# A change to a kernel

A Trainium2 kernel in raw Bass. Each change is traced through the code before it is run; then its result is given, and at the end why.

## The inputs

From the reference program:

~~~python
D_MODEL = 1024
BATCH = 1
SEQ = 512
DEPTH = 1
N_MEM = 256
GM_GROUPS = 4
GM_DIM = 128
GM_CHUNK = 128
GM_WIDTH = GM_GROUPS * GM_DIM
DN_HEADS = 4
DN_DK = 128
DN_DV = 128
DN_CHUNK = 64
CONV_W = 4
DN_QK = DN_HEADS * DN_DK
DN_V = DN_HEADS * DN_DV
MIX_WIDTH = GM_WIDTH + DN_V
D_FF = 4 * D_MODEL
XA_HEADS = 4
XA_DIM = D_MODEL // XA_HEADS
EPS = 1e-6
IN_SIZES = (GM_WIDTH, GM_WIDTH, DN_QK, DN_QK, DN_V, DN_V, DN_HEADS, DN_HEADS)
D_IN = 2 * GM_WIDTH + 2 * DN_QK + 2 * DN_V + 2 * DN_HEADS
CONV_WIDTH = D_MODEL
CONV_K = 3
HEAD_DIM = 64
N_Q_HEADS = 8
N_KV_HEADS = 2
GQA_GROUP = N_Q_HEADS // N_KV_HEADS
WINDOW = 128
BLOCK = WINDOW
ROPE_THETA = 10000.0
Q_WIDTH = N_Q_HEADS * HEAD_DIM
KV_WIDTH = N_KV_HEADS * HEAD_DIM
D_FF_2 = 2816
FFN_CONV_K = 3
EPS_2 = 1e-5
IN_SIZES_2 = (CONV_WIDTH, CONV_WIDTH, CONV_WIDTH, Q_WIDTH, KV_WIDTH, KV_WIDTH, D_MODEL, D_MODEL)
IN_WIDTH = sum(IN_SIZES_2)
IN_SPLITS = tuple(int(c) for c in np.cumsum(IN_SIZES_2)[:-1])
def setup_inputs(seed=0):
    out = dict(first_inputs(seed))
    for name, value in second_inputs(seed + 1).items():
        if name != "x":
            out[name + "_2"] = value
    return out
def setup_inputs(seed=0):
    import zlib
    import numpy as np
    out = dict(_drawn_inputs(seed))
    spreads = {}
    factors = {'gm_ln_g': 7.479,
     'gm_ln_b': 6.807,
     'gm_bs': 5.257,
     'dn_onorm': 5.26,
     'norm_xa': 8.0,
     'norm_mem': 8.0,
     'norm_mix_w_2': 2.923,
     'b_attn_out_2': 43.984,
     'sinks_2': 51.584,
     'norm_ffn_w_2': 13.571,
     'ffn_conv_b_2': 18.792,
     'norm_final_w_2': 8.255,
     'norm_ffn': 7.991,
     'b_in_2': 3.647}
    for name, (base, spread) in spreads.items():
        noise = np.random.default_rng([zlib.crc32(name.encode()), seed]).standard_normal(out[name].shape)
        drawn = base * np.exp(spread * noise) if base else spread * noise
        out[name] = __import__('jax').numpy.asarray(drawn.astype(out[name].dtype))
    for name, factor in factors.items():
        out[name] = (out[name] * factor).astype(out[name].dtype)
    return out
~~~

## The kernel

This version passes the check below. Parts that the changes do not touch are left out, as marked.

~~~python
from contextlib import ExitStack
import numpy as np
import concourse.bass as bass
from concourse import mybir
F32 = mybir.dt.float32
F32R = mybir.dt.float32r
I32 = mybir.dt.int32
ALU = mybir.AluOpType
ACT = mybir.ActivationFunctionType
AXIS_X = mybir.AxisListType.X
P = 128
D = 1024
KT = D // P
S = 512
NC = S // P
M = 256
MC = M // P
H = 4
XD = D // H
XT = XD // P
FF = 4 * D
FT = FF // P
F2T = 2816 // P
TAPS1, TAPS2 = 4, 3
PAD = TAPS1 - 1
EPS, EPS_2 = 1e-6, 1e-5
QH, KVH, HD = 8, 2, 64
QT = QH * HD // P
MASKED = -1e30
FFN_PARTS = [(k, min(k + KT, FT)) for k in range(0, FT, KT)]
# ... lines 31 to 36 stand in the diff
def weight_order():
    out = []
    def add(name, n, k0=0, k1=KT):
        out.append((name, n, k0, k1))
    for h in range(H):
        for part in range(3):
            add("qkv", part * H + h)
            if h == part == 0:
                add("logits", 0)
    for n in range(H):
        add("gu", n)
        add("gv", n)
# ... lines 49 to 81 left out
WEIGHTS = weight_order()
N_PROJ = len(WEIGHTS)
PROJ = {(name, n, k0): j for j, (name, n, k0, k1) in enumerate(WEIGHTS)}
COLUMNS = {}
# ... lines 86 to 94 left out
ROWS = {}
for _name, _n in (("gm_bs", H * P), ("a_log", H), ("dt_bias", H)):
    ROWS[_name] = (sum(n for _, n in ROWS.values()), _n)
N_ROWS = sum(n for _, n in ROWS.values())
LEVELS = P.bit_length() - 1
EYE, ONES, UPPER, BOUND, ROTATE, BAND = 0, 1, 2, 3, 4, 5
LEVEL0 = 7
N_MATRICES = LEVEL0 + LEVELS
# ... lines 103 to 106 left out
    before = np.where(i > j, 0.0, MASKED)
# ... lines 108 to 117 left out
        if (i + 1) * filler_steps // main_steps > i * filler_steps // main_steps:
            next(filler, None)
    for _ in filler:
        pass
def schedule():
    out, done, split = [], set(), [0]
    def add(kind, n=0):
        out.append((kind, n))
    def split_ahead(j):
        while split[0] < min(j + LEAD + 1, N_PROJ) and (split[0] < SLOTS or split[0] - SLOTS in done):
            add("split", split[0])
            split[0] += 1
# ... lines 130 to 135 stand in the diff
            done.add(j)
    def first_split(j):
        add("split", j)
        split[0] = j + 1
    aside, convolved, normed_heads = [], [], []
    def halves_and_aside(name, n):
        project(name, n, kb=KT // 2)
        while convolved:
            add("shape", convolved.pop(0))
        if aside:
            aside.pop(0)()
        yield
        project(name, n, ka=KT // 2)
# ... lines 149 to 237 left out
            yield
        add("b", (B_MIX, 2 * H - 1))
    def memory_keys_and_values():
        for t in range(KT):
            add("stage", (A_MEMORY, t))
        yield
        for n in range(KT):
            project("xa_wk", n)
            add("mem_k", n)
            yield
        for n in range(KT):
            project("xa_wv", n)
# ... lines 250 to 263 stand in the diff
    add("root", A_INPUT)
    next(filler)
    add("row", A_INPUT)
    for part in (logits, logits, query, key):
        next(part)
    while convolved:
        add("shape", convolved.pop(0))
    for part in (filler, logits, filler, logits):
        next(part)
    in_flight, waiting = [], list(range(H))
    while waiting or in_flight:
        next(filler, None)
# ... lines 276 to 324 left out
    for n in range(LEAD):
        project("xa_wo", n, ka=KT - XT)
# ... lines 327 to 432 left out
        self.handle, self.before, self.total = handle, {}, 0
# ... lines 434 to 436 left out
    def at(self, n=0, i=None):
        base, count = self.before[n]
        i = count if i is None else i
        assert 1 <= i <= count
        return self, base + i
class Landing:
    def __init__(self, handle):
        self.handle = handle
    def at(self, times=1):
        return self, 16 * times
# ... lines 447 to 449 left out
    def wait_ge(self, signal, value):
        if value > self.seen.get(signal, 0):
            self.seen[signal] = value
            self.engine.wait_ge(signal.handle, value)
class Turns:
    def __init__(self, size, table):
        self.slot, self.before = {}, {}
        held, last, at = [None] * size, [None] * size, 0
        for kind, n in SCHEDULE:
            for act, name in table(kind, n):
                if act == "+":
                    while held[at % size] is not None:
                        at += 1
                        assert at < 10**6
                    s = at % size
# ... lines 465 to 556 left out
    if kind in ("row", "rates", "decays", "mix_bias", "sums", "mix", "decay", "turn", "out", "mem_v_turn", "rotate",
                "value", "scores", "turn_probs", "attended"):
# ... lines 559 to 586 left out
        return [("+", (kind, n))]
    if kind == "b" and n[0] == B_CROSS:
        return [("-", ("attend_out", n[1]))]
    return []
TEMPS, SQUARES, SIDES = Turns(5, temp_turns), Turns(2, square_turns), Turns(4, side_turns)
def over_tokens(ap, n):
    return ap.unsqueeze(1).broadcast_to([ap.shape[0], n, ap.shape[1]])
def along(ap, n):
    return ap.unsqueeze(2).broadcast_to([ap.shape[0], ap.shape[1], n])
def chunked(ap):
    return ap.rearrange("p (c d) -> p c d", c=NC)
def heads(ap):
# ... lines 599 to 605 stand in the diff
            return (stack or base).enter_context(nc.sbuf_tensor(name, shape, dtype))
        def semaphore(name):
            return base.enter_context(nc.semaphore(name))
        def signal(name, kind, per=1):
            return Signal(semaphore(name), kind, per if callable(per) else lambda n: per)
# ... lines 611 to 616 stand in the diff
        a_lo = sbuf("a_lo", [P, KT, S], F32R)
        columns = sbuf("columns", [P, N_COLUMNS])
        sinks = sbuf("sinks", [P, QH])
        matrices = sbuf("matrices", [P, N_MATRICES, P])
        rstd = sbuf("rstd", [P, S])
        square_sum = sbuf("square_sum", [P, S])
        squares = [sbuf(f"square{i}", [P, S]) for i in range(2)]
        narrow = sbuf("narrow", [P, 16, H * NC])
# ... lines 625 to 631 stand in the diff
        delta = ExitStack()
        qk_t = sbuf("qk_t", [P, H, NC, P], stack=delta)
        y_a = sbuf("y_a", [P, H, S], stack=delta)
        qkv = sbuf("qkv", [P, 3 * H, S], stack=delta)
        k_dec = sbuf("k_dec", [P, H, NC, P], stack=delta)
        inv = [sbuf(f"inv{i}", [P, NC, P], stack=delta) for i in range(2)]
        inv_t = [sbuf(f"inv_t{i}", [P, NC, P], stack=delta) for i in range(2)]
        level_y = [sbuf(f"level_y{i}", [P, NC, P], stack=delta) for i in range(2)]
        strict_t = [sbuf(f"strict_t{i}", [P, NC, P], stack=delta) for i in range(2)]
        level_b = [[sbuf(f"level_b{i}{j}", [P, NC, P], stack=delta) for j in range(2)] for i in range(2)]
        gate = sbuf("gate", [P, H, S], stack=delta)
        rows = sbuf("rows", [P, N_ROWS], stack=delta)
        ws = sbuf("ws", [P, H, P], stack=delta)
# ... lines 645 to 648 left out
        mem_x = sbuf("mem_x", [P, KT, M], stack=delta)
# ... lines 650 to 683 left out
        eye, ones, upper, bound, rotate = (matrices[:, i, :] for i in (EYE, ONES, UPPER, BOUND, ROTATE))
        band = matrices[:, BAND:BAND + 2, :].rearrange("p a k -> p (a k)")
        (BETA, A_IN, NEG_ABS, SOFT, G, CUM, TOTAL, CUM_EXP, K_SCALE, TOTAL_EXP, B_CUM, RATE) = (
            small[:, i, :] for i in range(12))
        def column(name, n=0):
            at, size = COLUMNS[name]
            assert n < size
            return columns[:, at + n:at + n + 1]
        def row(name, a=0, b=None):
            at, size = ROWS[name]
            return rows[:, at + a:at + (size if b is None else b)]
# ... lines 695 to 700 left out
        def temp_wide(name, n=0):
            return wide[TEMPS.slot[name, n]]
        def square(name, n):
            return squares[SQUARES.slot[name, n]][:, :]
        def side(name, n=0):
            return banks[BANKS + SIDES.slot[name, n]][:, :]
        def root_of(g):
            return narrow[:, g, :]
        def unit_root(h):
            return narrow[:, 7 + h, :]
        OUT_ROOT, ROOT_TWO, ROOT_BOTH = (narrow[:, i, :] for i in (11, 12, 13))
        columns_landed, first_matrices_landed, consts_landed, mem_landed, pos_landed, out_landed, x_landed = (
# ... lines 713 to 720 stand in the diff
        square_pool = signal("square_pool", "square", lambda n: int(n[1] > 0 and n[0] != A_FINAL))
        square_dve = signal("square_dve", "square", lambda n: int(n[1] > 0 and n[0] == A_FINAL))
        square2_act = signal("square2_act", "square2")
        square2_pool = signal("square2_pool", "square2", lambda n: int(n > 0))
        root_pe = signal("root_pe", "root", lambda n: 2 if n == A_SECOND else 1)
        root_dve = signal("root_dve", "root", lambda n: 4 if n == A_SECOND else 1)
        root_pool = signal("root_pool", "root", lambda n: 3 if n == A_SECOND else 1)
        row_pe = signal("row_pe", "row", lambda n: 2 if n == A_SECOND else 1)
        row_act = signal("row_act", "row", lambda n: 2 if n == A_SECOND else int(n != A_FINAL))
        conv_dve, conv_act = signal("conv_dve", "conv", 2 + TAPS1 - 1), signal("conv_act", "conv")
        shape_act = signal("shape_act", "shape", lambda n: 2 if n < 2 * H else 1)
        logits_dve = signal("logits_dve", "logits")
# ... lines 733 to 799 left out
        mm_from = {j: ka for j, ka, kb in PLACE["mm"] if kb == WEIGHTS[j][3]}
# ... lines 801 to 811 left out
        def full(name, n, k0=0):
            return banks[PROJ[name, n, k0] % BANKS][:, :]
# ... lines 814 to 816 left out
        def stage_source(g, t):
            if g == A_INPUT:
                return x0[:, t, :], column("norm_mix", t), x_tile_landed[t].at()
            if g == A_MEMORY:
                return mem_x[:, t, :], column("norm_mem", t), mem_landed.at()
# ... lines 822 to 922 left out
        def tensor_program(pe):
            q = Waits(pe)
            def column_sums(to, what, last_signal):
                for c in range(to.shape[1]):
                    t = pe.matmul(to[:, c:c + 1], what[:, chunk(c)], ones[:, 0:1], start=True, stop=True)
                if last_signal is not None:
                    t.then_inc(last_signal.handle, 1)
            def spread(to, columns_of, last_signal):
                for c in range(to.shape[1] // P):
                    t = pe.matmul(to[:, chunk(c)], columns_of[:, c:c + 1].broadcast_to([P, P]), eye, start=True, stop=True)
                t.then_inc(last_signal.handle, 1)
            def wait_side(name, n=0):
# ... lines 935 to 948 stand in the diff
                        if name in OPERAND:
                            g = OPERAND[name]
                            hi, lo = (m_hi[:, k, :], m_lo[:, k, :]) if g == A_MEMORY else (a_hi[:, k, :], a_lo[:, k, :])
                            q.wait_ge(*stage_act.at((g, k)))
                            q.wait_ge(*stage_dve.at((g, k)))
                        else:
                            g = b_generation(name, k0)
                            t = k - k0
                            hi, lo = b_hi[:, b_slot(g, t), :], b_lo[:, b_slot(g, t), :]
                            q.wait_ge(*b_act.at((g, t)))
                            if g == B_MIX and t < H:
# ... lines 960 to 963 left out
                        pe.matmul(to, w_hi[:, slot, at], hi, start=k == k0, stop=False)
                        pe.matmul(to, w_hi[:, slot, at], lo, start=False, stop=False)
                        t = pe.matmul(to, w_lo[:, slot, at], hi, start=False, stop=k == k1 - 1)
                    if kb == k1:
                        t.then_inc(mm_pe.handle, 1)
                elif kind == "root":
                    q.wait_ge(*first_matrices_landed.at())
# ... lines 971 to 988 left out
                elif kind == "rates":
                    logits = side("rates")[:, 0:NC * 2 * H].rearrange("p (c n) -> p c n", c=NC)
                    q.wait_ge(*logits_dve.at())
                    q.wait_ge(*first_matrices_landed.at())
                    wait_side("rates")
                    for c in range(NC):
                        t = pe.transpose(logits[:, c, :], temp("logits")[0:2 * H, chunk(c)], matrices[0:2 * H, EYE, 0:2 * H])
# ... lines 996 to 1002 left out
                elif kind == "mix_bias":
                    q.wait_ge(*ws_pool.at())
                    wait_side("mix_bias")
                    pe.matmul(side("mix_bias"), ones, ws[:, :, :].rearrange("p h t -> p (h t)"), start=True, stop=True
# ... lines 1007 to 1018 left out
                elif kind == "statistics":
# ... lines 1020 to 1022 left out
                    for c in range(NC):
                        t = pe.transpose(bank[:, chunk(c)], temp("v", n)[:, chunk(c)], eye)
                    t.then_inc(statistics_pe.handle, 1)
                elif kind == "mix":
# ... lines 1027 to 1030 left out
                    for c in range(NC):
                        t = pe.matmul(bank[:, chunk(c)], temp("normed", n)[:, chunk(c)], ws[:, n, :], start=True, stop=True)
                    t.then_inc(mix_pe.handle, 1)
                elif kind == "decay":
# ... lines 1035 to 1037 left out
                    for c in range(NC):
                        col = n * NC + c
                        t = pe.matmul(bank[:, chunk(c)], G[:, col:col + 1].broadcast_to([P, P]), upper, start=True, stop=True)
                    t.then_inc(decay_pe.handle, 1)
                elif kind == "strict":
# ... lines 1043 to 1047 left out
                    for c in range(NC):
                        pe.matmul(kk_bank[:, chunk(c)], kh[:, c, :], kh[:, c, :], start=True, stop=True)
                        t = pe.matmul(qk_bank[:, chunk(c)], kh[:, c, :], qh[:, c, :], start=True, stop=True)
# ... lines 1051 to 1053 left out
                    for c in range(NC):
                        col = n * NC + c
                        t = pe.matmul(beta_bank[:, chunk(c)], BETA[:, col:col + 1].broadcast_to([P, P]), eye, start=True, stop=True)
                    t.then_inc(strict_pe.handle, 1)
                elif kind == "turn":
# ... lines 1059 to 1061 left out
                    for c in range(NC):
                        t = pe.transpose(bank[:, chunk(c)], inv_t[n % 2][:, c, :], eye)
                    t.then_inc(turn_pe.handle, 1)
                elif kind == "level_y":
# ... lines 1066 to 1074 left out
                    for c in range(NC):
                        t = pe.matmul(bank[:, chunk(c)], b[:, c, :], x[:, c, :], start=True, stop=True)
                    t.then_inc(level_y_pe.handle, 1)
                    if level == LEVELS - 1:
# ... lines 1079 to 1082 left out
                        for c in range(NC):
                            pe.transpose(side("k_turn", h)[:, chunk(c)], kh[:, c, :], eye)
                            t = pe.transpose(side("v_turn", h)[:, chunk(c)], vh[:, c, :], eye)
                        t.then_inc(level_y_pe.handle, 1)
                elif kind == "level_x":
# ... lines 1088 to 1092 left out
                    for c in range(NC):
                        t = pe.matmul(side("xt", n)[:, chunk(c)], y[:, c, :], x_t[:, c, :], start=True, stop=True)
                    t.then_inc(level_x_pe.handle, 1)
                    if level < LEVELS - 1:
                        wait_side("x", n)
                        for c in range(NC):
                            t = pe.matmul(side("x", n)[:, chunk(c)], x_t[:, c, :], y[:, c, :], start=True, stop=True)
                        t.then_inc(level_x_pe.handle, 1)
                elif kind == "solve":
# ... lines 1102 to 1106 left out
                    for c in range(NC):
                        pe.matmul(side("w", n)[:, chunk(c)], kb_t[:, c, :], x_t[:, c, :], start=True, stop=True)
                        t = pe.matmul(side("u", n)[:, chunk(c)], x_t[:, c, :], vb_t[:, c, :], start=True, stop=True)
# ... lines 1110 to 1142 left out
                elif kind == "mem_v_turn":
                    q.wait_ge(*mem_v_dve.at(n))
                    wait_side("mem_v_turn", n)
                    for c in range(MC):
                        t = pe.transpose(side("mem_v_turn", n)[:, chunk(c)], temp("mem_v", n)[:, chunk(c)], eye)
                    t.then_inc(mem_v_turn_pe.handle, 1)
                elif kind == "attend":
                    q.wait_ge(*query_dve.at((n + 1) * XT - 1))
                    q.wait_ge(*mem_k_dve.at(KT - 1))
                    for c in range(NC):
# ... lines 1153 to 1155 left out
                        for k in range(XT):
                            t = pe.matmul(bank[:, c % 2 * M:(c % 2 + 1) * M], xa_q[:, n * XT + k, chunk(c)], mem_k[:, n * XT + k, :],
# ... lines 1158 to 1160 left out
                elif kind == "attend_turn":
                    q.wait_ge(*attend_dve.at(n))
                    for c in range(MC):
                        bank = side("attend_turn", (n, c))
                        wait_side("attend_turn", (n, c))
                        for s in range(NC):
                            t = pe.transpose(bank[:, chunk(s)], probs[n % 2][:, s, chunk(c)], eye)
                        t.then_inc(attend_turn_pe.handle, 1)
                elif kind == "attend_out":
# ... lines 1170 to 1172 left out
                    for c in range(MC):
                        t = pe.matmul(side("attend_out", n), mem_v[:, c, chunk(n)], probs_t[:, c, :], start=c == 0, stop=c == MC - 1)
                    t.then_inc(attend_out_pe.handle, 1)
                elif kind == "rotate":
                    to = q2[:, n, :] if n < QT else k2[:, :]
                    q.wait_ge(*leave_q_act.at(n))
                    q.wait_ge(*consts_landed.at(4))
                    wait_side("rotate", n)
                    pe.matmul(side("rotate", n), rotate, to, start=True, stop=True).then_inc(rotate_pe.handle, 1)
                elif kind == "value":
                    q.wait_ge(*value_act.at(0, 1))
                    wait_side("value")
                    for c in range(NC):
                        t = pe.transpose(side("value")[:, chunk(c)], temp("value")[:, chunk(c)], eye)
                    t.then_inc(value_pe.handle, 1)
                elif kind == "scores":
# ... lines 1189 to 1192 left out
                    for i in range(2):
                        t = pe.matmul(b[:, i, :], q2[part, 2 * pair + i, chunk(block)], k2[part, (block + 1) * P - width:(block + 1) * P],
                                      start=True, stop=True)
                    t.then_inc(scores_pe.handle, 1)
                elif kind == "turn_probs":
# ... lines 1198 to 1202 left out
                    for a in range(halves):
                        for i in range(2):
                            t = pe.transpose(b[:, a, i, :], s[:, i, chunk(a)], eye)
                    t.then_inc(turn_probs_pe.handle, 1)
                elif kind == "attended":
                    block, g, pair, halves, width, part = window(n * QT // 2)
                    bank = side("attended", n)
                    q.wait_ge(*turn_probs_act.at(n * (QT // 2) + QT // 2 - 1))
                    q.wait_ge(*value_act.at(0, 2))
                    wait_side("attended", n)
                    for a in range(halves):
                        t = pe.matmul(bank[part, :], v2[:, block - halves + 1 + a, part],
                                      probs2_t[:, a, :, :].rearrange("p h q -> p (h q)"), start=a == 0, stop=a == halves - 1)
# ... lines 1216 to 1232 stand in the diff
                    q.wait_ge(*ready)
                    if g != A_INPUT:
                        q.wait_ge(*multiplied(*a_free(g)))
                    if g == A_SECOND:
                        q.wait_ge(*gain_dve.at())
                    hi = m_hi[:, t, :] if g == A_MEMORY else a_hi[:, t, :]
                    act.activation(hi, x, ACT.Copy, scale=gain).then_inc(stage_act.handle, 1)
                elif kind == "square":
                    g, t = n
                    x, gain, ready = stage_source(g, t)
                    q.wait_ge(*ready)
                    if t:
# ... lines 1245 to 1266 left out
                elif kind == "row" and n != A_FINAL:
                    q.wait_ge(*row_pe.at(n, 1))
                    if n == A_MEMORY:
                        act.activation(mem_rstd[:, :], side("row", n)[:, 0:M], ACT.Copy).then_inc(row_act.handle, 1)
                    else:
                        if n != A_INPUT:
                            q.wait_ge(*rstd_used(n))
                        act.activation(rstd[:, :], side("row", n), ACT.Copy).then_inc(row_act.handle, 1)
                    if n == A_SECOND:
                        q.wait_ge(*row_pe.at(n, 2))
                        act.activation(rstd1[:, :], side("row1"), ACT.Copy).then_inc(row_act.handle, 1)
                elif kind == "conv":
# ... lines 1279 to 1282 left out
                    act.activation(temp("acc", n), temp("buf", n), ACT.Copy, scale=column("dn_conv", (TAPS1 - 1) * 3 * H + n)
# ... lines 1284 to 1293 left out
                elif kind == "rates":
# ... lines 1295 to 1299 left out
                    q.wait_ge(*consts_landed.at(4))
# ... lines 1301 to 1327 left out
                elif kind == "level_y":
# ... lines 1329 to 1332 left out
                    act.activation(level_y[h % 2][:, :, :], chunked(side("level_y", n)), ACT.Copy).then_inc(level_y_act.handle, 1)
                elif kind == "solve":
                    kh, vh = (chunked(qkv[:, i * H + n, :]) for i in (1, 2))
                    q.wait_ge(*solve_pe.at(n))
                    act.activation(kh, chunked(side("w", n)), ACT.Copy).then_inc(solve_act.handle, 1)
                    act.activation(vh, chunked(side("u", n)), ACT.Copy).then_inc(solve_act.handle, 1)
                elif kind == "state":
                    q.wait_ge(*state_pe.at(n))
                    act.activation(qk_t[:, :, n, :], heads(side("o", n)), ACT.Copy).then_inc(state_act.handle, 1)
# ... lines 1342 to 1350 left out
                elif kind == "b":
# ... lines 1352 to 1358 left out
                    act.activation(b_hi[:, b_slot(g, i), :], x, ACT.Copy).then_inc(b_act.handle, 1)
                elif kind == "mem_v_turn":
                    q.wait_ge(*mem_v_turn_pe.at(n))
                    act.activation(mem_v[:, :, chunk(n)], side("mem_v_turn", n)[:, 0:M].rearrange("p (c d) -> p c d", c=MC),
                                   ACT.Copy).then_inc(mem_v_turn_act.handle, 1)
                elif kind == "reload":
# ... lines 1365 to 1367 left out
                    for t in range(KT):
                        act.dma_start(xs[:, t, :], x_in[t]).then_inc(x_landed.handle, 16)
# ... lines 1370 to 1378 left out
                elif kind == "attend_turn":
                    for c in range(MC):
# ... lines 1381 to 1383 left out
                        act.activation(probs_t[:, c, :], side("attend_turn", (n, c)), ACT.Copy).then_inc(attend_turn_act.handle, 1)
                elif kind == "tables":
# ... lines 1386 to 1388 left out
                    act.dma_start(temp("angle").bitcast(I32), positions_in.partition_broadcast(P)).then_inc(pos_landed.handle, 16)
# ... lines 1390 to 1399 left out
                elif kind == "value":
# ... lines 1401 to 1403 left out
                    act.activation(v2[:, :, :], chunked(side("value")), ACT.Copy).then_inc(value_act.handle, 1)
# ... lines 1405 to 1414 left out
                elif kind == "turn_probs":
# ... lines 1416 to 1420 left out
                    act.activation(probs2_t[:, 0:halves, 2 * pair:2 * pair + 2, :],
                                   side("turn_probs", n)[:, 0:2 * width].rearrange("p (a h q) -> p a h q", a=halves, h=2),
                                   ACT.Copy).then_inc(turn_probs_act.handle, 1)
                elif kind == "cx":
# ... lines 1425 to 1427 left out
                    act.activation(temp("cx", n), temp("cc", n), ACT.Copy, scale=column("conv_mix", (TAPS2 - 1) * KT + n)
# ... lines 1429 to 1432 left out
                elif kind == "gate_a":
                    q.wait_ge(*gate_a_dve.at(n))
                    act.activation(temp("gate_a", n), temp("gate_a", n), ACT.Sigmoid, bias=column("b_ga", n)).then_inc(gate_a_act.handle, 1)
                elif kind == "up":
                    free = temp_free("y", n)
                    if free:
                        q.wait_ge(*free)
                    q.wait_ge(*up_dve.at(n, 1))
                    act.activation(temp("y", n), temp("up", n), ACT.Copy, scale=column("ffn_conv", (TAPS2 - 1) * F2T + n)
                                   ).then_inc(up_act.handle, 1)
                    q.wait_ge(*up_dve.at(n))
# ... lines 1444 to 1449 stand in the diff
                    q.wait_ge(*free)
            def leave(to, name, n, k0=0, scale=rstd, width=S):
                q.wait_ge(*multiplied(name, n, k0))
                if scale is rstd:
                    g = OPERAND[name]
                    q.wait_ge(*row_act.at(g, 1))
                else:
                    q.wait_ge(*row_act.at(A_MEMORY))
                return dve.tensor_tensor(to, full(name, n, k0)[0:to.shape[0], 0:width], scale[0:to.shape[0], 0:width], ALU.mult)
            def taps(acc, buf, count, weight, done, n, first):
                for i in range(count - 1):
                    q.wait_ge(*done.at(n, first + i))
                    at = PAD - (count - 1) + i
                    dve.scalar_tensor_tensor(acc, buf[:, at:at + S], weight(i), acc, ALU.mult, ALU.add).then_inc(done.handle, 1)
            q.wait_ge(*columns_landed.at())
            for kind, n in SCHEDULE:
                if kind == "split":
                    q.wait_ge(*split_act.at(n))
# ... lines 1468 to 1473 stand in the diff
                    hi, lo = (m_hi[:, t, :], m_lo[:, t, :]) if g == A_MEMORY else (a_hi[:, t, :], a_lo[:, t, :])
                    q.wait_ge(*ready)
                    q.wait_ge(*stage_act.at(n))
                    dve.scalar_tensor_tensor(lo, x, gain, hi.bitcast(F32), ALU.mult, ALU.subtract).then_inc(stage_dve.handle, 1)
                elif kind == "square" and n[0] == A_FINAL and n[1]:
                    q.wait_ge(*square_act.at(n))
                    if n[1] == 1:
                        q.wait_ge(*square_act.at((A_FINAL, 0)))
                    else:
                        q.wait_ge(*square_dve.at((A_FINAL, n[1] - 1)))
                    dve.tensor_tensor(square_sum[:, :], square_sum[:, :], square("square", n), ALU.add).then_inc(square_dve.handle, 1)
# ... lines 1485 to 1501 left out
                elif kind == "rates":
                    logits = side("rates")[:, 0:NC * 2 * H].rearrange("p (c n) -> p c n", c=NC)
                    q.wait_ge(*rates_pe.at())
                    q.wait_ge(*consts_landed.at(4))
# ... lines 1506 to 1518 left out
                elif kind == "decays":
# ... lines 1520 to 1523 left out
                    dve.tensor_tensor(K_SCALE, TOTAL, CUM, ALU.subtract).then_inc(decays_dve.handle, 1)
                    q.wait_ge(*decays_act.at(0, 1))
                    dve.tensor_tensor(B_CUM, BETA, CUM_EXP, ALU.mult).then_inc(decays_dve.handle, 1)
                elif kind == "mix_bias":
                    q.wait_ge(*mix_bias_pe.at())
                    for i in range(H):
                        t = dve.scalar_tensor_tensor(mix_bias[:, i, :], side("mix_bias")[:, chunk(i)], column("ln_b", i),
# ... lines 1531 to 1554 left out
                elif kind == "statistics":
# ... lines 1556 to 1559 left out
                    for c in range(NC):
                        dve.bn_stats(stats[:, c, :], bank[:, chunk(c)]).then_inc(statistics_dve.handle, 1)
# ... lines 1562 to 1565 left out
                elif kind == "normalise":
# ... lines 1567 to 1569 left out
                    for c in range(NC):
                        t = dve.tensor_scalar(normed[:, chunk(c)], bank[:, chunk(c)], mean_var[:, c, 0:1], mean_var[:, c, 1:2],
                                              ALU.subtract, ALU.mult)
# ... lines 1573 to 1584 left out
                elif kind == "decay":
# ... lines 1586 to 1590 left out
                    dve.tensor_tensor(decay[:, :, :], chunked(side("decay", n)), along(CUM[:, n * NC:(n + 1) * NC], P), ALU.subtract
                                      ).then_inc(decay_dve.handle, 1)
                    q.wait_ge(*first_matrices_landed.at())
                    q.wait_ge(*decay_dve.at(n, 1))
                    dve.tensor_tensor(decay[:, :, :], decay[:, :, :], over_tokens(bound, NC), ALU.min).then_inc(decay_dve.handle, 1)
                elif kind == "strict":
# ... lines 1597 to 1603 left out
                    q.wait_ge(*consts_landed.at(4))
                    q.wait_ge(*strict_dve.at(n, 2))
                    dve.tensor_tensor(b[:, :, :], st[:, :, :], over_tokens(matrices[:, LEVEL0, :], NC), ALU.mult).then_inc(strict_dve.handle, 1)
                    q.wait_ge(*strict_dve.at(n, 3))
                    dve.tensor_tensor(x_t[:, :, :], over_tokens(eye, NC), b[:, :, :], ALU.subtract).then_inc(strict_dve.handle, 1)
# ... lines 1609 to 1625 left out
                elif kind == "level_x":
# ... lines 1627 to 1629 left out
                    if level < LEVELS - 1:
                        dve.tensor_tensor(x[:, :, :], x[:, :, :], chunked(side("x", n)), ALU.subtract).then_inc(level_x_dve.handle, 1)
                    dve.tensor_tensor(x_t[:, :, :], x_t[:, :, :], chunked(side("xt", n)), ALU.subtract).then_inc(level_x_dve.handle, 1)
                elif kind == "fresh":
# ... lines 1634 to 1638 left out
                    else:
                        q.wait_ge(*fresh_pe.at(n))
                        q.wait_ge(*state_pe.at(n - 1))
                        dve.tensor_tensor(v_new[:, :, :], u[:, :, n, :], heads(side("fresh", n)), ALU.subtract).then_inc(fresh_dve.handle, 1)
# ... lines 1643 to 1661 left out
                elif kind == "b" and (n[0] != B_MIX or n[1] >= H):
# ... lines 1663 to 1666 left out
                    dve.tensor_tensor(lo, x, hi.bitcast(F32), ALU.subtract).then_inc(b_dve.handle, 1)
# ... lines 1668 to 1703 left out
                elif kind == "tables":
# ... lines 1705 to 1718 left out
                    for to, quarter in ((rope_sin, 0.0), (rope_cos, 0.25)):
# ... lines 1720 to 1724 left out
                        dve.tensor_scalar(turns, turns, magic, None, ALU.subtract).then_inc(tables_dve.handle, 1)
# ... lines 1726 to 1760 left out
                elif kind == "scores":
# ... lines 1762 to 1765 left out
                    own_sinks = sinks[:, g * QT + 2 * pair:g * QT + 2 * pair + 2]
# ... lines 1767 to 1785 left out
                elif kind == "attended":
                    block, g, pair, halves, width, part = window(n * QT // 2)
                    q.wait_ge(*attended_pe.at(n))
                    dve.tensor_copy(q2[part, :, chunk(block)], side("attended", n)[part, :].rearrange("p (h q) -> p h q", h=QT)
# ... lines 1790 to 1835 left out
                    taps(temp("y", n), temp_wide("up", n), TAPS2, lambda i: column("ffn_conv", i * F2T + n), up_dve, n, 2)
                elif kind == "gated":
                    g, y = temp("g", n), temp("y", n)
                    wait_temp("g", n)
                    leave(g, "gate2", n).then_inc(gated_dve.handle, 1)
                    q.wait_ge(*up_act.at(n, 2))
                    q.wait_ge(*gated_dve.at(n, 1))
                    dve.tensor_tensor(y, y, g, ALU.mult).then_inc(gated_dve.handle, 1)
                elif kind == "final":
                    q.wait_ge(*row_pe.at(A_FINAL))
                    q.wait_ge(*square_act.at((A_FINAL, n)))
                    dve.scalar_tensor_tensor(xs[:, n, :], xs[:, n, :], column("norm_final2", n), side("row", A_FINAL), ALU.mult, ALU.mult
# ... lines 1848 to 1863 stand in the diff
                    g, t = n
                    total = temp("mem_sum")[:, 0:M] if g == A_MEMORY else square_sum[:, :]
                    q.wait_ge(*square_act.at(n))
                    q.wait_ge(*(square_act.at((g, 0)) if t == 1 else square_pool.at((g, t - 1))))
                    pool.tensor_tensor(total, total, square("square", n)[:, 0:total.shape[1]], ALU.add).then_inc(square_pool.handle, 1)
                    if n == (A_INPUT, KT - 1):
                        q.wait_ge(*consts_landed.at(4))
                        pool.affine_select(out=ws[:, :, :], in_=ws[:, :, :], pattern=[[0, H], [1, P]], compare_op=ALU.is_ge, fill=0.0,
                                           base=0, channel_multiplier=-1).then_inc(ws_pool.handle, 1)
                elif kind == "square2" and n:
                    q.wait_ge(*square2_act.at(n))
                    q.wait_ge(*(square2_act.at(0) if n == 1 else square2_pool.at(n - 1)))
# ... lines 1876 to 1891 left out
                elif kind == "strict":
                    q.wait_ge(*consts_landed.at(4))
                    q.wait_ge(*strict_dve.at(n, 2))
                    pool.tensor_tensor(level_b[n % 2][1][:, :, :], strict_t[n % 2][:, :, :], over_tokens(matrices[:, LEVEL0 + 1, :], NC), ALU.mult
# ... lines 1896 to 1900 left out
                elif kind == "level_y" and n[1] < LEVELS - 1:
# ... lines 1902 to 1906 left out
                    pool.tensor_tensor(level_b[h % 2][(level + 1) % 2][:, :, :], strict_t[h % 2][:, :, :],
                                       over_tokens(matrices[:, LEVEL0 + level + 1, :], NC), ALU.mult).then_inc(level_y_pool.handle, 1)
# ... lines 1909 to 1915 left out
                elif kind == "b" and n[0] == B_MIX and n[1] < H:
                    g, i = n
                    q.wait_ge(*b_act.at(n))
                    pool.tensor_tensor(b_lo[:, i, :], y_a[:, i, :], b_hi[:, i, :].bitcast(F32), ALU.subtract).then_inc(b_pool.handle, 1)
# ... lines 1920 to 1922 left out
                    q.wait_ge(*tables_act.at())
                    pool.tensor_tensor(to, to, rope_cos[:, :], ALU.mult).then_inc(rotate_pool.handle, 1)
                    q.wait_ge(*rotate_dve.at(n))
                    q.wait_ge(*rotate_pool.at(n, 1))
                    pool.tensor_tensor(to, to, temp("other", n), ALU.add).then_inc(rotate_pool.handle, 1)
                elif kind == "scores":
                    block, g, pair, halves, width, part = window(n)
                    s = scores2[n % 2][:, 0:2 * width].rearrange("p (h k) -> p h k", h=2)
                    q.wait_ge(*scores_dve.at(n))
                    pool.tensor_tensor(s, s, along(soft2[n % 2][:, 4, :], width), ALU.mult).then_inc(scores_pool.handle, 1)
        def sync_program(sp):
# ... lines 1934 to 1952 stand in the diff
            q.wait_ge(*out_landed.at(KT))
        block = base.enter_context(nc.Block())
        block.sync(sync_program)
        block.tensor(tensor_program)
        block.scalar(scalar_program)
        block.vector(vector_program)
        block.gpsimd(pool_program)
def tiled(w):
    k, n = w.shape
    return w.reshape(k // P, P, n // P, P).transpose(2, 0, 1, 3)
def paired_heads(w, axis):
    shape = list(w.shape)
    parts = shape[:axis] + [KVH, QT, HD] + shape[axis + 1:]
    return np.swapaxes(w.reshape(parts), axis, axis + 1).reshape(shape)
def kernel(**inputs):
# ... lines 1968 to 1973 left out
    at = np.cumsum([0, D, D, D, QH * HD, KVH * HD, KVH * HD, D, D])
# ... lines 1975 to 1987 left out
    weights = np.zeros((N_PROJ, P, KT, P), np.float32)
    for j, (name, n, k0, k1) in enumerate(WEIGHTS):
        weights[j, :, 0:k1 - k0] = units[name][n, k0:k1].transpose(1, 0, 2)
    def cols(vector):
        return vector.reshape(-1, P).T
# ... lines 1993 to 1998 left out
        "norm_ffn": cols(a["norm_ffn"]), "norm_final": cols(a["norm_final"]), "norm_mix2": cols(a["norm_mix_w_2"]),
        "norm_ffn2": cols(a["norm_ffn_w_2"]), "norm_final2": cols(a["norm_final_w_2"]),
        "dn_conv": taps(a["dn_conv"][0]), "dn_onorm": cols(a["dn_onorm"]),
        "ln_g": cols(a["gm_ln_g"]), "ln_b": cols(a["gm_ln_b"]),
        "b_cb": cols(b_cb), "b_cc": cols(b_cc), "b_cx": cols(b_cx), "b_q": cols(paired_heads(b_q, 0)),
        "b_k": cols(b_k), "b_v": cols(b_v), "b_gc": cols(b_gc), "b_ga": cols(b_ga),
        "conv_mix": taps(a["conv_mix_w_2"][0]), "b_attn_out": cols(a["b_attn_out_2"]),
        "ffn_conv": taps(a["ffn_conv_w_2"][0]), "ffn_conv_b": cols(a["ffn_conv_b_2"]), **constant,
    }
    rows = {"gm_bs": a["gm_bs"], "a_log": a["dn_a_log"],
            "dt_bias": a["dn_dt_bias"]}
# ... lines 2010 to 2016 stand in the diff
        "sinks_in": a["sinks_2"][0],
        "matrices_in": constant_matrices(),
        "positions_in": a["positions_2"][0],
    }
    arrays = {name: np.ascontiguousarray(value) for name, value in arrays.items()}
    nc = bacc.Bacc("TRN2", target_bir_lowering=False, num_devices=1)
    args = [nc.dram_tensor(name, v.shape, mybir.dt.from_np(v.dtype), kind="ExternalInput").ap()
            for name, v in arrays.items()]
    out = nc.dram_tensor("out", (KT, P, S), F32, kind="ExternalOutput").ap()
    build_program(nc, *args, out)
    result = run_bass_kernel_spmd(nc, [arrays], core_ids=[0]).results[0]["out"]
    return np.ascontiguousarray(result.reshape(D, S).T)[None]
~~~

## The check

Each version is built for the chip and then run in the instruction-level simulator with its race detector on. The run must end, and the outputs must be finite and agree with the reference within bounds. A version can fail by a data race, a semaphore race, a deadlock, NaN or inf, wrong values, a read of memory that it has not written, or a refusal by the build. The simulator fills memory that was never written with NaN and refuses most reads of bytes that still belong to an earlier tile. The race detector takes semaphore waits and drains, with what follows from them, as order. Queue order serves between TensorE's matmuls and transposes, except in the row-tile case below; on another engine it does not order a compute instruction's write after an earlier compute instruction's read, whatever the distance. It also counts as data races, when nothing orders them, two engines on one PSUM bank and 32-partition quadrant, reads included; two matmuls from different row tiles of one tiling mode into one bank and quadrant; and two Pool instructions in which different Q7 cores both read or both write the same 16 partitions, the cores being counted from each operand's start partition. A wait on an engine's compute instruction covers its earlier compute instructions. Most reads of SBUF or PSUM bytes last written under another tensor's name are refused, padding included.

## Change 1, to the kernel above

~~~diff
--- before.py
+++ after.py
@@ -31,6 +31,8 @@
 FFN2_PARTS = [(k, min(k + KT, F2T)) for k in range(0, F2T, KT)]
 SLOTS = 4
 LEAD = SLOTS - 1
+FRONT = 3
+WARM = 24
 BANKS = 4
 A_INPUT, A_MEMORY, A_CROSS, A_FFN, A_SECOND, A_FFN2, A_FINAL = range(7)
 B_MIX, B_CROSS, B_FFN, B_CONV, B_ATTN, B_MERGED, B_FFN2 = 0, 1, 2, 6, 7, 8, 9
@@ -130,6 +132,9 @@
     def project(name, n, k0=0, ka=None, kb=None):
         j = PROJ[name, n, k0]
         ka, kb = WEIGHTS[j][2] if ka is None else ka, WEIGHTS[j][3] if kb is None else kb
+        if j < FRONT:
+            done.add(j)
+            return
         split_ahead(j)
         add("mm", (j, ka, kb))
         if kb == WEIGHTS[j][3]:
@@ -250,14 +255,13 @@
             add("mem_v", n)
             yield
             add("mem_v_turn", n)
-    first_split(0)
     for t in range(KT):
         add("stage", (A_INPUT, t))
-    first_split(1)
-    for t in range(KT):
+        add("front", t)
         add("square", (A_INPUT, t))
-        if t == KT // 2:
-            first_split(2)
+        for j in range(FRONT):
+            add("mm", (j, t, t + 1))
+    first_split(FRONT)
     query, key, logits, filler = conv_qkv(0), conv_qkv(H), gates(), projections()
     for tile in (query, query, logits, key, key):
         next(tile)
@@ -599,7 +603,7 @@
     return ap.rearrange("p (h d) -> p h d", h=H)
 def chunk(c):
     return slice(c * P, (c + 1) * P)
-def build_program(nc, x_in, mem_in, weights_in, ws_in, columns_in, rows_in, sinks_in, matrices_in,
+def build_program(nc, x_in, mem_in, front_in, weights_in, ws_in, columns_in, rows_in, sinks_in, matrices_in,
                   positions_in, out):
     with ExitStack() as base:
         def sbuf(name, shape, dtype=F32, stack=None):
@@ -611,6 +615,7 @@
         def landing(name):
             return Landing(semaphore(name))
         raw = sbuf("w_raw", [P, SLOTS, KT * P])
+        raw_front = raw[:, 0:FRONT, :].rearrange("p j c -> p (j c)").rearrange("p (t c) -> p t c", t=KT)
         w_hi = sbuf("w_hi", [P, SLOTS, KT * P], F32R)
         w_lo = sbuf("w_lo", [P, SLOTS, KT * P], F32R)
         a_hi = sbuf("a_hi", [P, KT, S], F32R)
@@ -625,7 +630,8 @@
         wide = [sbuf(f"temp{i}", [P, PAD + S]) for i in range(5)]
         gain12 = sbuf("gain12", [P, KT])
         banks = [base.enter_context(nc.psum_tensor(f"bank{i}", [P, S], F32)) for i in range(8)]
-        sbuf("line_pad", [P, 32])
+        warm = sbuf("warm", [P, 2 * P + 2])
+        sbuf("line_pad", [P, 24])
         x_first = ExitStack()
         x0 = sbuf("x_first", [P, KT, S], stack=x_first)
         x_first.close()
@@ -713,8 +719,11 @@
             landing(n) for n in ("columns_landed", "first_matrices_landed", "consts_landed", "mem_landed",
                                  "pos_landed", "out_landed", "x_landed"))
         x_tile_landed = [landing(f"x_tile_landed{t}") for t in range(KT)]
+        front_landed = [landing(f"front_landed{t}") for t in range(KT)]
         raw_landed = [landing(f"raw_landed{i}") for i in range(SLOTS)]
         split_act, split_dve = signal("split_act", "split"), signal("split_dve", "split")
+        front_act, front_dve = signal("front_act", "front"), signal("front_dve", "front")
+        warm_ready = Landing(semaphore("warm_ready"))
         mm_pe = signal("mm_pe", "mm", lambda n: int(n[2] == WEIGHTS[n[0]][3]))
         stage_act, stage_dve = signal("stage_act", "stage"), signal("stage_dve", "stage")
         square_act = signal("square_act", "square")
@@ -935,14 +944,21 @@
                 free = side_free(name, n)
                 if free:
                     q.wait_ge(*free)
+            pe.wait_ge(warm_ready.handle, 1)
+            for i in range(WARM):
+                pe.matmul(banks[BANKS][:, 0:P], warm[:, 0:P], warm[:, P:2 * P], start=True, stop=True)
             for kind, n in SCHEDULE:
                 if kind == "mm":
                     j, ka, kb = n
                     name, i, k0, k1 = WEIGHTS[j]
                     width = M if name in ("xa_wk", "xa_wv") else S
                     to, slot = banks[j % BANKS][:, 0:width], j % SLOTS
-                    q.wait_ge(*split_act.at(j))
-                    q.wait_ge(*split_dve.at(j))
+                    if j < FRONT:
+                        q.wait_ge(*front_act.at(ka))
+                        q.wait_ge(*front_dve.at(ka))
+                    else:
+                        q.wait_ge(*split_act.at(j))
+                        q.wait_ge(*split_dve.at(j))
                     if j >= BANKS:
                         q.wait_ge(*evacuated(j - BANKS))
                     for k in range(ka, kb):
@@ -1216,17 +1232,23 @@
                     t.then_inc(attended_pe.handle, 1)
         def scalar_program(act):
             q = Waits(act)
-            for t in (0, 2):
-                act.dma_start(x0[:, t, :], x_in[t]).then_inc(x_tile_landed[t].handle, 16)
+            for t in range(KT):
+                act.dma_start(raw_front[:, t, :], front_in[t]).then_inc(front_landed[t].handle, 16)
+            act.wait_ge(warm_ready.handle, 1)
+            act.activation(warm[:, 2 * P:2 * P + 1], warm[:, 2 * P + 1:2 * P + 2], ACT.Copy)
             q.wait_ge(*columns_landed.at())
             for kind, n in SCHEDULE:
                 if kind == "split":
-                    q.wait_ge(*raw_landed[n % SLOTS].at(n // SLOTS + 1))
+                    q.wait_ge(*raw_landed[n % SLOTS].at(n // SLOTS + (n % SLOTS >= FRONT)))
                     if n >= SLOTS:
                         name, i, k0, k1 = WEIGHTS[n - SLOTS]
                         q.wait_ge(*multiplied(name, i, k0))
                     size = (WEIGHTS[n][3] - WEIGHTS[n][2]) * P
                     act.activation(w_hi[:, n % SLOTS, 0:size], raw[:, n % SLOTS, 0:size], ACT.Copy).then_inc(split_act.handle, 1)
+                elif kind == "front":
+                    q.wait_ge(*front_landed[n].at())
+                    act.activation(w_hi[:, 0:FRONT, chunk(n)], raw_front[:, n, :].rearrange("p (j c) -> p j c", j=FRONT), ACT.Copy
+                                   ).then_inc(front_act.handle, 1)
                 elif kind == "stage":
                     g, t = n
                     x, gain, ready = stage_source(g, t)
@@ -1444,6 +1466,7 @@
                     act.activation(temp("y", n), temp("y", n), ACT.Silu, bias=column("ffn_conv_b", n)).then_inc(up_act.handle, 1)
         def vector_program(dve):
             q = Waits(dve)
+            dve.memset(warm[:, :], 0.0).then_inc(warm_ready.handle, 1)
             def wait_temp(name, n=0):
                 free = temp_free(name, n)
                 if free:
@@ -1468,6 +1491,10 @@
                     size = (WEIGHTS[n][3] - WEIGHTS[n][2]) * P
                     dve.tensor_tensor(w_lo[:, n % SLOTS, 0:size], raw[:, n % SLOTS, 0:size], w_hi[:, n % SLOTS, 0:size].bitcast(F32),
                                       ALU.subtract).then_inc(split_dve.handle, 1)
+                elif kind == "front":
+                    q.wait_ge(*front_act.at(n))
+                    dve.tensor_tensor(w_lo[:, 0:FRONT, chunk(n)], raw_front[:, n, :].rearrange("p (j c) -> p j c", j=FRONT),
+                                      w_hi[:, 0:FRONT, chunk(n)].bitcast(F32), ALU.subtract).then_inc(front_dve.handle, 1)
                 elif kind == "stage":
                     g, t = n
                     x, gain, ready = stage_source(g, t)
@@ -1848,16 +1875,9 @@
                                              ).then_inc(final_dve.handle, 1)
         def pool_program(pool):
             q = Waits(pool)
-            m_in = matrices_in.rearrange("p (m c) -> p m c", c=P)
             def power(ap, signal_of):
                 q.wait_ge(*first_matrices_landed.at())
                 pool.tensor_tensor(ap, ap, column("minus_half").broadcast_to([P, ap.shape[1]]), ALU.pow).then_inc(signal_of.handle, 1)
-            pool.dma_start(matrices[:, 0:ROTATE, :], m_in[:, 0:ROTATE, :]).then_inc(first_matrices_landed.handle, 16)
-            pool.dma_start(rows[:, :], rows_in.partition_broadcast(P)).then_inc(consts_landed.handle, 16)
-            pool.dma_start(matrices[:, ROTATE:, :], m_in[:, ROTATE:, :]).then_inc(consts_landed.handle, 16)
-            pool.dma_start(sinks[:, :], sinks_in.partition_broadcast(P)).then_inc(consts_landed.handle, 16)
-            pool.dma_start(ws[:, :, :], ws_in).then_inc(consts_landed.handle, 16)
-            pool.dma_start(mem_x[:, :, :], mem_in).then_inc(mem_landed.handle, 16)
             q.wait_ge(*columns_landed.at())
             for kind, n in SCHEDULE:
                 if kind == "square" and n[1] and n[0] != A_FINAL:
@@ -1934,19 +1954,27 @@
             q = Waits(sp)
             def load_weights(j):
                 size = (WEIGHTS[j][3] - WEIGHTS[j][2]) * P
-                sp.dma_start(raw[:, j % SLOTS, 0:size], weights_in[j, :, 0:size]).then_inc(raw_landed[j % SLOTS].handle, 16)
+                sp.dma_start(raw[:, j % SLOTS, 0:size], weights_in[j - FRONT, :, 0:size]).then_inc(raw_landed[j % SLOTS].handle, 16)
+            m_in = matrices_in.rearrange("p (m c) -> p m c", c=P)
             sp.dma_start(columns[:, :], columns_in).then_inc(columns_landed.handle, 16)
-            load_weights(0)
             for t in range(KT):
-                if t not in (0, 2):
-                    sp.dma_start(x0[:, t, :], x_in[t]).then_inc(x_tile_landed[t].handle, 16)
-                if t == KT // 2:
-                    load_weights(1)
-            for j in range(2, N_PROJ):
-                if j >= SLOTS:
+                sp.dma_start(x0[:, t, :], x_in[t]).then_inc(x_tile_landed[t].handle, 16)
+            load_weights(FRONT)
+            sp.dma_start(matrices[:, 0:ROTATE, :], m_in[:, 0:ROTATE, :]).then_inc(first_matrices_landed.handle, 16)
+            sp.dma_start(rows[:, :], rows_in.partition_broadcast(P)).then_inc(consts_landed.handle, 16)
+            sp.dma_start(matrices[:, ROTATE:, :], m_in[:, ROTATE:, :]).then_inc(consts_landed.handle, 16)
+            sp.dma_start(sinks[:, :], sinks_in.partition_broadcast(P)).then_inc(consts_landed.handle, 16)
+            sp.dma_start(ws[:, :, :], ws_in).then_inc(consts_landed.handle, 16)
+            for j in range(FRONT + 1, N_PROJ):
+                if j < SLOTS + FRONT:
+                    q.wait_ge(*front_act.at(KT - 1))
+                    q.wait_ge(*front_dve.at(KT - 1))
+                else:
                     q.wait_ge(*split_act.at(j - SLOTS))
                     q.wait_ge(*split_dve.at(j - SLOTS))
                 load_weights(j)
+                if j == SLOTS + FRONT:
+                    sp.dma_start(mem_x[:, :, :], mem_in).then_inc(mem_landed.handle, 16)
             for n in range(KT):
                 q.wait_ge(*final_dve.at(n))
                 sp.dma_start(out[n], xs[:, n, :]).then_inc(out_landed.handle, 16)
@@ -2010,7 +2038,8 @@
     arrays = {
         "x_in": a["x"][0].T.reshape(KT, P, S),
         "mem_in": a["mem"][0].T.reshape(KT, P, M).transpose(1, 0, 2),
-        "weights_in": weights.reshape(N_PROJ, P, KT * P),
+        "front_in": weights[0:FRONT].transpose(2, 1, 0, 3).reshape(KT, P, FRONT * P),
+        "weights_in": weights[FRONT:].reshape(N_PROJ - FRONT, P, KT * P),
         "ws_in": a["gm_ws"][0].transpose(2, 0, 1),
         "columns_in": np.concatenate([vectors[name] for name in COLUMNS], axis=1),
         "rows_in": np.concatenate([rows[name].reshape(-1) for name in ROWS]),
~~~

### Trace

1. Hunks in diff order.
 - Constants `FRONT = 3`, `WARM = 24`.
 - `project` returns early for j < 3 after `done.add(j)`.
 - The opening of the schedule becomes stage, `front`, square and three one-chunk `mm` entries per t, then `first_split(3)`.
 - `build_program` gains `front_in`, and `raw_front` is a view of `raw` slots 0 to 2.
 - SBUF gains `warm` [P, 258], and `line_pad` drops from 32 to 24 columns.
 - New semaphores: eight `front_landed`, `front_act`, `front_dve`, `warm_ready`.
 - PE gains 24 warm matmuls into `banks[4]` and new waits for j < 3.
 - ACT issues the front loads, a one-column activation, a new raw count and the `front` branch. DVE gains a memset and a `front` branch.
 - Pool loses six loads; SP gains them, all x tiles, and a new weight loop.
 - The host splits `weights` into `front_in` and `weights_in`.

2. Which weights are the front? `weight_order` gives 0 = qkv 0, 1 = logits 0 (added after h = part = 0), 2 = qkv 4, each with k0 = 0, k1 = 8. All have operand A_INPUT unless OPERAND, which is left out, says otherwise; the unchanged mm branch already treats them through it.

3. Layout. `weights[0:FRONT]` is (3, P, 8, P); `transpose(2, 1, 0, 3)` gives (8, P, 3, P), reshaped to (8, P, 384), so column j*128+c of tile t is weight j, chunk t. `raw_front` flattens 3*1024 = 3072 columns into 8 tiles of 384, the same size. The view `"p (j c) -> p j c"` with j = 3 is [P,3,128], and so is `w_hi[:, 0:FRONT, chunk(n)]`. Weight j, chunk t lands in slot j, chunk t, where `slot = j % SLOTS` finds it for k0 = 0. The bytes are `raw`'s own name. The dict order x, mem, front, weights, ws matches the new signature.

4. The front chain, t = 0, 4, 7. ACT waits `front_landed[n].at()` = 16 on a semaphore of its own, writes `w_hi`, increments `front_act` to 1, 5, 8. DVE waits for that value, subtracts into `w_lo`, increments `front_dve`. PE waits both at `ka`, and each mm covers one k (`ka` = t, `kb` = t+1), so one value suffices; it also waits stage ACT and DVE at (g, k). ACT and DVE may both access SBUF, and the fp32r output and its bitcast follow the split branch's form.

5. Do three open accumulation groups disturb one another? Targets are `banks[0]`, `banks[1]`, `banks[2]`. The Trainium skill's PSUM page says a group's first matmul clears bits only in its own 2 KiB bank, and start is set only at k = 0 and stop only at k = 7. Interleaved groups in separate banks stay intact.

6. `mm_pe` counts entries with `n[2] == WEIGHTS[n[0]][3]`: (0,7,8), (1,7,8), (2,7,8), values 1, 2, 3 in PE order. `mm_from` becomes 7 for each. The body of `multiplied` is left out; `mm_from` supplies the finishing entry's key, and the printed increment at `kb == k1` fires for that entry.

7. Could `done` release a slot too early in the halves? `project(..., kb=KT // 2)` now adds j at the first half. Those mm entries already precede it in SCHEDULE, so the release is late, not early. `first_split(3)` sets split[0] = 4. At project(3), `split_ahead` reaches min(7, N_PROJ), adding 4, 5, 6 as 0, 1, 2 are in `done`. Split 4 on ACT waits `multiplied` of weight 0 before overwriting `w_hi` slot 0; DVE follows through `split_act`. The finishing mm waited `front_dve` 8, so DVE's read of the old `w_hi` is ordered too.

8. Raw reuse and counts.
 - Slot 0: first `raw_landed[0]` load is j = 4, wait 4//4+0 = 1, value 16; j = 8 waits 32.
 - Slot 3: j = 3 waits 0+1 = 1; j = 7 waits 2.
 - SP waits `front_act` and `front_dve` at 7 before loads 4, 5, 6, so every reader of tiles straddling slots 0 to 2 is finished, and all front loads have landed because ACT waited for each.
 - Load 7 waits split 3, load 8 split 4. Splits 0 to 2 are never looked up: the loop's least `j - SLOTS` is 3.
 - `weights_in[j - FRONT]` starts at 0 and ends at N_PROJ-4, the last row.
 Each slot's next load follows the wait for its last split, so two increments never mix on one semaphore.

9. Deadlock around the moved loads? SP issues columns, x tiles, weight 3, matrices, rows, sinks and ws before its first wait. `consts_landed.at(4)` needs 64: rows, matrices from ROTATE, sinks, ws are four loads. Pool's wait for them at square (A_INPUT, 7) therefore cannot depend on the front. mem is issued after load 7, which needs split 3 only; split 3 stands directly after the front, before any generator's memory stage. ACT square t depends on Pool's earlier additions, which depend on earlier squares. No cycle closes.

10. Are the moved loads legal from SP? They are plain copies; a partition-broadcast source already goes through ACT for positions. The DMA page limits casts to GpSimd, so a dtype mismatch would matter: destinations are F32, and the host dtype lines of `constant_matrices` are left out. Nothing printed shows a cast. Consumers wait on the same semaphores, and the printed `m_in` users in Pool were only the removed loads.

11. Does anything alias? x0 is 16 KiB; `qk_t` and `y_a` in the delta stack are 8 KiB each, exactly covering it. `rows`, `ws` and `mem_x` lie beyond, so the new load times cannot meet x0 bytes.

12. The warm-up. DVE's memset writes all 258 columns, increments `warm_ready` to 1; PE and ACT wait for 1, with no other increment. PE reads columns 0 to 255; ACT reads 257 and writes 256, so no bytes are shared between PE's reads and ACT's write. Both matmul operands are F32 [P,128], output 128 columns of bank 4.

13. Can the warm writes to bank 4 collide? The first printed side user after the front is `root` A_INPUT, whose `column_sums` uses full-height operands on PE, thus the same row tile and queue order. The Trainium skill's TensorE page says matmuls start and complete in program order, so another engine's wait on a later PE instruction covers the 24 earlier ones. The result is never read and the next group starts afresh.

14. Space grows by 1032-32 = 1000 bytes per partition before any allocator rounding; several allocations are left out, so no total can be formed. Eleven semaphores are added under the 256 on the core, of which some are reserved; that total is also partly unseen.

15. No fault is found. The riskiest new access is load 4 overwriting `raw` slot 0 while front tiles straddle slots; `q.wait_ge(*front_dve.at(KT - 1))` with its ACT twin closes it. The remaining doubt is space and the unseen dtype and helper lines. The forecast is that the version passes.

Verdict before the run: it passes the check (chance of passing: 86 in 100).

### Result

The version passed the check. It also gave the right result on a Trainium2 chip.

## Why change 1 passed

A near version failed with a data race:

~~~text
RaceCondition: Single-core race (core 0)
WRITE(warm) without proper synchronization with prior op READ(warm) which is PE instruction #21, but this WRITE is only synchronized with PE instructions through #0.
Prior Instruction I-893 :  PE Matmult out=[dt.float32@bank4_set:[[512, 128], [1, 128]]] in=[dt.float32@warm_set+128:[[256, 128], [1, 128]], dt.float32@warm_set:[[256, 128], [1, 128]]] start_tensor_calc=True stop_tensor_calc=True tile_size=(128, 128) tile_position=(0, 0) 
Current Instruction I-9412 : ACT Activation wait:S[warm_ready]>=1 out=[dt.float32@warm_set:[[256, 128], [1, 1]]] in=[dt.float32@warm_set+1:[[256, 128], [1, 1]], 0, 1, 0] func=ActivationFunctionType.Copy 
~~~

From that version to this one:

~~~diff
--- before.py
+++ after.py
@@ -631,6 +631,6 @@
         gain12 = sbuf("gain12", [P, KT])
         banks = [base.enter_context(nc.psum_tensor(f"bank{i}", [P, S], F32)) for i in range(8)]
-        warm = sbuf("warm", [P, 2 * P])
-        sbuf("line_pad", [P, 32])
+        warm = sbuf("warm", [P, 2 * P + 2])
+        sbuf("line_pad", [P, 24])
         x_first = ExitStack()
         x0 = sbuf("x_first", [P, KT, S], stack=x_first)
@@ -1236,5 +1236,5 @@
                 act.dma_start(raw_front[:, t, :], front_in[t]).then_inc(front_landed[t].handle, 16)
             act.wait_ge(warm_ready.handle, 1)
-            act.activation(warm[:, 0:1], warm[:, 1:2], ACT.Copy)
+            act.activation(warm[:, 2 * P:2 * P + 1], warm[:, 2 * P + 1:2 * P + 2], ACT.Copy)
             q.wait_ge(*columns_landed.at())
             for kind, n in SCHEDULE:
~~~

The place that could most easily have broken is the one-column activation that ACT issues at start while TensorE runs its `WARM = 24` matmuls. Both engines wait only for `warm_ready` >= 1, raised by DVE's memset, and nothing orders them with each other. What keeps them apart is the address: the matmuls read `warm[:, 0:P]` and `warm[:, P:2 * P]`, columns 0 to 255, while ACT reads column 257 and writes column 256.

The near version had `warm` with 2 * P columns, and `act.activation(warm[:, 0:1], warm[:, 1:2], ACT.Copy)` wrote column 0. The message names that pair: a matmul reading `warm_set`, and the ACT activation, with `S[warm_ready]>=1` as its wait, writing `warm_set`. It reports PE instruction #21 as the unordered read, with synchronisation only through #0. The two added columns and the moved activation remove it.

The rule is the checker's: a write after another engine's read needs an order. The message applies it, and the skill's architecture page calls unsynced concurrent access a real hazard. In the near version every value is zero, so a chip would likely show no change; not run there.

The front chain holds through `front_act` and `front_dve`, which SP awaits before loads 4 to 6.

The trace in hindsight. The forecast was right. Step 12 decided it: "ACT reads 257 and writes 256", against PE's columns 0 to 255, is exactly the separation the near version lacked. Step 15 named load 4 into `raw` as the riskiest access instead; that one is closed by the `front_act` and `front_dve` waits at KT - 1.

Steps 2, 6, 9 and 13 lean on left-out lines: `OPERAND`, `multiplied`, the ACT square waits and the side-bank turns. The pass settles for the simulator, and the chip's right result for the chip, the doubts of steps 10 and 14 on dtypes, space and semaphore count.

To carry over. When a warm-up or table-loading dummy instruction is added, check that its operand bytes, the output above all, are disjoint from what another engine reads after waiting on the same single semaphore, since that shared wait orders neither engine against the other.
